# A change to a kernel

A Trainium2 kernel in raw Bass. Each change is traced through the code before it is run; then its result is given, and at the end why.

## The inputs

From the reference program:

~~~python
D_MODEL = 1024
BATCH = 1
SEQ = 256
DEPTH = 1
D_CONV = D_MODEL // 2
D_POOL = D_MODEL // 2
D_SC = D_MODEL // 2
CONV_A_K = 31
SC_K = 3
POOL_WINDOWS = (2, 4, 8, 16)
N_POOL_GROUPS = len(POOL_WINDOWS)
POOL_GROUP_DIM = D_POOL // N_POOL_GROUPS
POOL_OUT_DIM = D_MODEL // N_POOL_GROUPS
MAX_WINDOW = max(POOL_WINDOWS)
N_BRANCH = 3
PROJ_SPLITS = (D_CONV, 2 * D_CONV, 2 * D_CONV + D_POOL, 2 * D_CONV + D_POOL + D_SC,
               2 * D_CONV + D_POOL + 2 * D_SC, 2 * D_CONV + D_POOL + 3 * D_SC)
D_IN_PROJ = 2 * D_CONV + D_POOL + 3 * D_SC + N_BRANCH * D_MODEL
N_MEM = 256
XATTN_HEADS = 4
XATTN_HEAD_DIM = D_MODEL // XATTN_HEADS
MOE_GROUPS = 4
EXPERTS_PER_GROUP = 4
N_EXPERTS = MOE_GROUPS * EXPERTS_PER_GROUP
EXPERT_TOP_K = 2
D_EXPERT = D_MODEL // 4
EPS = 1e-6
DEPTH_2 = 2
N_MIXERS = 2
N_NSA_LAYERS = (DEPTH_2 + 1) // 2
N_DIFF_LAYERS = DEPTH_2 // 2
HEAD_DIM = 64
ROPE_DIM = HEAD_DIM // 4
ROPE_THETA = 500000.0
NSA_HEADS = D_MODEL // HEAD_DIM
def setup_inputs(seed=0):
    out = dict(first_inputs(seed))
    for name, value in second_inputs(seed + 1).items():
        if name != "x":
            out[name + "_2"] = value
    return out
def setup_inputs(seed=0):
    import zlib
    import numpy as np
    out = dict(_drawn_inputs(seed))
    spreads = {}
    factors = {'ln_a_g': 2.955,
     'ln_a_b': 2.871,
     'pool_scale': 4.573,
     'norm_x_g': 8.0,
     'norm_mem_g': 4.842,
     'b_rg': 8.0,
     'b_re': 8.0,
     'norm_f_g': 3.289,
     'ln_mix_g_2': 8.0,
     'ln_mlp_g_2': 2.886,
     'b_ada_2': 2.696,
     'nsa_b_gate_2': 8.0,
     'nsa_q_gain_2': 8.0,
     'nsa_k_gain_2': 8.0,
     'nsa_pe_k_2': 8.0,
     'nsa_pe_v_2': 3.385,
     'diff_q_gain_2': 8.0,
     'diff_k_gain_2': 8.0,
     'diff_lk1_2': 3.752,
     'diff_lq2_2': 8.0,
     'diff_lk2_2': 8.0,
     'diff_subln_g_2': 172.739}
    for name, (base, spread) in spreads.items():
        noise = np.random.default_rng([zlib.crc32(name.encode()), seed]).standard_normal(out[name].shape)
        drawn = base * np.exp(spread * noise) if base else spread * noise
        out[name] = __import__('jax').numpy.asarray(drawn.astype(out[name].dtype))
    for name, factor in factors.items():
        out[name] = (out[name] * factor).astype(out[name].dtype)
    return out
~~~

## The kernel

This version passes the check below. Parts that the changes do not touch are left out, as marked.

~~~python
from contextlib import ExitStack
import numpy as np
import concourse.bass as bass
from concourse import mybir
F32 = mybir.dt.float32
F32R = mybir.dt.float32r
BF16 = mybir.dt.bfloat16
I32 = mybir.dt.int32
ALU = mybir.AluOpType
ACT = mybir.ActivationFunctionType
AXX = mybir.AxisListType.X
P = 128
T = 256
D = 1024
KB = D // P
EPS = 1e-6
RAW = 2
SPL = 4
PE_W = 2048
BANKS = 4
# ... lines 21 to 96 left out
def VEC_SOURCES(a):
    def rows(v):
        return v.rearrange("(b f) -> b f", f=P)
    src = {"mix_g": rows(a["norm_mix_g"][0]), "conv_b": rows(a["conv_a_b"][0]), "ln_g": rows(a["ln_a_g"][0]),
           "ln_b": rows(a["ln_a_b"][0]), "pool_s": rows(a["pool_scale"][0]), "x_g": rows(a["norm_x_g"][0]),
           "mem_g": rows(a["norm_mem_g"][0]), "ffn_g": rows(a["norm_ffn_g"][0]), "f_g": rows(a["norm_f_g"]),
           "mix2_g": a["ln_mix_g_2"].rearrange("l (b f) -> (l b) f", f=P),
           "mlp2_g": a["ln_mlp_g_2"].rearrange("l (b f) -> (l b) f", f=P),
           "conv_c": a["conv_c_w"][0].rearrange("k (b f) -> (k b) f", f=P), "cond": rows(a["c_2"][0]),
           "subln": a["diff_subln_g_2"]}
    out = [(VEC[n], s) for n, s in src.items()]
    out.append((P, a["conv_a_w"][0].rearrange("k (b f) -> (k b) f", f=P)))
    out.append((2 * P, a["b_ada_2"].rearrange("l (b f) -> (l b) f", f=P)))
    out.append((2 * P + 96, a["nsa_pe_k_2"][0].rearrange("(j l) d -> j (l d)", l=2)))
    out.append((2 * P + 112, a["nsa_pe_v_2"][0].rearrange("(j l) d -> j (l d)", l=2)))
    return out
# ... lines 113 to 128 left out
class Chain:
    def __init__(self, eng, sem, turn):
        self.eng, self.sem, self.turn, self.n = eng, sem, turn, 0
    def did(self, ins):
        ins.then_inc(self.sem, 1)
        self.n += 1
    def settle(self):
        self.eng.wait_ge(self.sem, self.turn.at("chain", self.n))
def panel_plan(a):
# ... lines 138 to 167 left out
    for i, name in ((2, "n_ks"), (4, "n_kw"), (0, "n_kc"), (1, "n_vc"), (3, "n_vs"), (5, "n_vw")):
        add(name, [cols(n_in, D + i * HID)])
# ... lines 170 to 178 left out
    add("d_q", [cols(d_in, i * HID) for i in range(4)])
    add("d_k", [cols(d_in, D + i * HID) for i in range(4)])
    add("d_v", [cols(d_in, 2 * D + i * HID) for i in range(4)])
    add("d_o", [cols(a["diff_w_out_2"][0], i * HID) for i in range(4)])
    add("mlp1", mlp(1))
    return plan, first
def fill_plan():
    first, count, at = {}, {}, 0
    for name, n in (("x_t", 4), ("mix_stat", 1), ("vecs", 1), ("a_gate", 2), ("mem_t", 4), ("a_val", 2), ("mem_stat", 1),
                    ("c_x", 2), ("c_c", 2), ("c_b", 2), ("u_pool", 2), ("gates", 12), ("x_k", 4), ("ln_stat", 1), ("x_v", 2), ("lv_stat", 1),
                    ("x_v2", 2), ("c_out", 4), ("a_out", 4), ("pool_out", 4), ("w_o", 4), ("x_stat", 1),
                    ("x_q", 4), ("x_att", 2 * X_HEADS), ("x_o", 4), ("ffn_stat", 1), ("router", 1),
                    ("moe_head", 1), ("gate_rows", 8), ("moe_up0", 1), ("moe", 45), ("f_stat", 1), ("n_stat", 1), ("n_q", 3), ("n_rot0", 1), ("n_q3", 1), ("n_rot1", 1), ("n_ks", 1), ("n_rot2", 1), ("n_kw", 1),
                    ("n_rot3", 1), ("n_kc", 1), ("n_rot4", 1), ("n_sums", 1), ("n_vc", 1), ("n_rot5", 1), ("n_spread", 4),
                    ("cmp_hid_k", 1), ("n_spread2", 2), ("n_vs", 1), ("cmp_hid_v", 1), ("cmp_k", 1), ("n_vw", 1), ("cmp_v", 1),
                    ("n_gate", 1), ("cmp_score", 1), ("n_att", 2 * HEADS), ("n_o", 4), ("m0_stat", 1), ("mlp0", 2 * CHUNKS - 1),
                    ("d_stat", 1), ("d_q", 4), ("d_k", 4), ("d_sums", 1), ("d_v", 2), ("d_spread", 8),
                    ("d_v2", 1), ("d_rope", 4), ("d_v3", 1), ("d_rope2", 4), ("d_att", 2 * DIFF_HEADS), ("s_sums", 1), ("s_spread", 4), ("d_o", 4),
# ... lines 197 to 201 left out
def program(nc, a, out):
    plan, PN = panel_plan(a)
    FL, FL_N = fill_plan()
    ctx = ExitStack()
    with ctx:
        def sb(name, shape, dt=F32):
            return ctx.enter_context(nc.sbuf_tensor(name, shape, dt))
        sems = {}
        NORMS = ("x", "ffn", "f", "n", "m0", "d", "m1")
# ... lines 211 to 220 left out
        def S(name):
            name = shared(name)[0]
            if name not in sems:
                sems[name] = ctx.enter_context(nc.semaphore(name))
            return sems[name]
# ... lines 226 to 228 left out
        x_t = sb("x_t", [P, KB, T])
        h_hi = sb("h_hi", [P, KB, T], F32R)
        h_lo = sb("h_lo", [P, KB, T], F32R)
# ... lines 232 to 236 left out
        ident, ones = const["ident"], const["ones"]
# ... lines 238 to 241 left out
        vec_in = sb("vec_in", [P, 3, P])
        vec = sb("vec", [P, 3, P])
        norm = sb("norm", [P, 3, T])
        stat = sb("stat", [P, 64])
        note = sb("note", [P, 16])
        eps = sb("eps", [P, 1])
# ... lines 248 to 259 left out
        NBLK = 66
        arena = sb("arena", [P, NBLK * T])
        def blk(i, n=1):
            return arena[:, i * T:(i + n) * T].rearrange("p (b t) -> p b t", b=n)
        def flat(i, off, n):
            return arena[:, i * T + off:i * T + off + n]
        ring = ctx.enter_context(nc.psum_tensor("ring", [P, BANKS * 512], F32))
        acc = [ctx.enter_context(nc.psum_tensor(f"acc{i}", [P, 512], F32)) for i in range(4)]
        def bank(f):
            return ring[:, (f % BANKS) * 512:(f % BANKS + 1) * 512]
# ... lines 270 to 272 left out
        def vcol(name, i=0):
            return vec[:, 0, VEC[name] + i:VEC[name] + i + 1]
        X_IN, M_IN, SQ = 0, 8, 16
        GATES, MEM_T, KEYS, A_PAD, SIG, CX, CB, MERGED = 0, 24, 32, 40, 45, 49, 53, 57
# ... lines 277 to 280 left out
        SQX, Q, X_P, X_PT = 40, 48, 0, 4
# ... lines 282 to 319 left out
        D_Q, D_K, D_SQ, D_TMP, D_V, D_SPREAD, D_P, D_PT, D_HEADS = 0, 8, 16, 34, 48, 56, 16, 22, 25
# ... lines 321 to 342 left out
        def mod_fill(l, i):
            step = STEPS - 2 if i >= 12 else 4 * (i // 4) + 2 + (i % 4) // 2
            return (up_fill(step + 1) if l == 0 else chunk_fill(0, step + 1)) + 1 + list(turns_of(step)).index(i)
        def turn_blocks(i):
            return range(3 * i, 3 * i + 3) if i < 12 else range(4 * i - 12, 4 * i - 8)
        def loads(sp, turn):
            sp.dma_start(const["ident"][:], a["k_ident"]).then_inc(S("ident_landed"), 16)
            x_rows = a["x"][0].rearrange("(t p) n -> p t n", p=P)
            sp.dma_start(arena[:, 0:2048].rearrange("p (t n) -> p t n", t=2), x_rows).then_inc(S("x_landed"), 16)
            for p in range(RAW):
                load_panel(sp, turn, p)
            vec_loads(sp, VEC_SOURCES(a)[9:])
            sp.wait_ge(S("vecs_landed"), 16 * N_VEC_DMA)
            m_rows = a["mem"][0].rearrange("(t p) n -> p t n", p=P)
            sp.dma_start(arena[:, 2048:4096].rearrange("p (t n) -> p t n", t=2), m_rows).then_inc(S("mem_landed"), 16)
        def vec_loads(eng, sources):
            for row, src in sources:
                part, at = divmod(row, P)
                eng.dma_start(vec_in[at:at + src.shape[0], part, 0:src.shape[1]], src).then_inc(S("vecs_landed"), 16)
        def load_panel(sp, turn, p):
            if p >= RAW:
                sp.wait_ge(S("panel_split"), turn.at("panel", p - RAW + 1))
            _, k, n = plan[p].shape
            sp.dma_start(raw[p % RAW][:, 0:k * n].rearrange("p (k n) -> p k n", k=k), plan[p])\
              .then_inc(S(f"raw_landed{p % RAW}"), 16)
        def load_loop(sp, turn, p0, per, sources):
            with sp.Fori(0, LOOP_TRIPS) as r:
                turn.reg, turn.step = r, {"panel": per}
                for j in range(per):
                    p = p0 + j
                    sp.wait_ge(S("panel_split"), turn.at("panel", p - RAW + 1))
                    src = sources(j, r)
                    _, k, n = src.shape
                    sp.dma_start(raw[p % RAW][:, 0:k * n].rearrange("p (k n) -> p k n", k=k), src)\
# ... lines 377 to 397 left out
        def drained_wait(eng, f):
            eng.wait_ge(S(f"drained{f % BANKS}"), f // BANKS + 1)
        block = ctx.enter_context(nc.Block())
        @block.sync
        def _(sp):
# ... lines 403 to 415 left out
            for n in range(4):
                c, t = divmod(n, 2)
                drained_wait(sp, FL["out_t"] + n)
                sp.dma_start(out[0][t * P:(t + 1) * P, c * 512:(c + 1) * 512], flat(0, n * 512, 512))\
                  .then_inc(S("stored"), 16)
            sp.wait_ge(S("stored"), 64)
        @block.gpsimd
        def _(pool):
            nc.gpsimd.memset(eps[:], EPS).then_inc(S("pads"), 1)
# ... lines 425 to 446 left out
            for i, name in enumerate(("diff_lq1_2", "diff_lk1_2", "diff_lq2_2", "diff_lk2_2")):
                pool.dma_start(lam_in[:, i, :], a[name].to_broadcast([P, HD])).then_inc(S("small_landed"), 16)
# ... lines 449 to 511 left out
            pool.dma_start(flat(ROPE_C, 0, T).bitcast(I32), a["positions_2"].to_broadcast([P, T])).then_inc(S("pos_landed"), 16)
            pool.wait_ge(*sig("n_ready", KB))
            for at, pe0 in ((Z_K, 96), (Z_V, 112)):
# ... lines 515 to 517 left out
                nc.gpsimd.tensor_copy(pad[:, 0:32:2], vec[:, 2, pe0:pe0 + 16]).then_inc(S("cmp_pads"), 1)
# ... lines 519 to 522 left out
        def _(pe):
            turn = Turn()
            use = {"acc": 0}
            def mm(dst, lhs, rhs, start, stop, **kw):
                return nc.tensor.matmul(dst, lhs, rhs, start=start, stop=stop, **kw)
            def open_fill(f):
                if f >= BANKS:
                    pe.wait_ge(S(f"drained{f % BANKS}"), turn.at("bank", f // BANKS))
            def keep_busy(f, n):
                open_fill(f)
                for _ in range(n):
                    mm(bank(f)[:, 0:T], ident[:], ident[:].unsqueeze(1).to_broadcast([P, 2, P]), True, True)
            def open_panel(p):
                pe.wait_ge(S("panel_split"), turn.at("panel", p + 1))
            def linear(p, f, nk, nb, hi, lo, ready=None, dst=None):
                open_panel(p)
                wh = w_hi[p % SPL][:, 0:nk * nb * P].rearrange("p (k n) -> p k n", k=nk)
                wl = w_lo[p % SPL][:, 0:nk * nb * P].rearrange("p (k n) -> p k n", k=nk)
                for b in range(nb):
                    if b % 2 == 0:
                        open_fill(f + b // 2)
                    o = bank(f + b // 2)[:, (b % 2) * T:(b % 2 + 1) * T]
                    for k in range(nk):
                        if ready and b == 0:
                            ready(k)
                        c = slice(b * P, (b + 1) * P)
                        mm(o, wh[:, k, c], hi(k), k == 0, False)
                        mm(o, wh[:, k, c], lo(k), False, False)
                        last = mm(o, wl[:, k, c], hi(k), False, k == nk - 1)
                last.then_inc(S("panel_done"), 1)
            def linear_first(panels, f, ready):
                for i in range(len(panels)):
                    open_panel(panels[i])
                    open_fill(f + i)
                for k in range(KB):
                    ready(k)
                    for i, p in enumerate(panels):
                        wh = w_hi[p % SPL][:].rearrange("p (k n) -> p k n", k=KB)
                        wl = w_lo[p % SPL][:].rearrange("p (k n) -> p k n", k=KB)
                        for b in range(2):
                            o, c = bank(f + i)[:, b * T:(b + 1) * T], slice(b * P, (b + 1) * P)
                            mm(o, wh[:, k, c], h_hi[:, k, :], k == 0 and b == 0, False, skip_group_check=True)
                            mm(o, wh[:, k, c], h_lo[:, k, :], False, False, skip_group_check=True)
                            last = mm(o, wl[:, k, c], h_hi[:, k, :], False, k == KB - 1, skip_group_check=True)
                        if k == KB - 1:
                            last.then_inc(S("panel_done"), 1)
# ... lines 569 to 592 left out
            def full(name, ready=None, norm=None, split=None, together=2):
                if split is not None:
                    linear_first([PN[name] + i for i in range(together)], FL[name], block_ready(split))
                for i in range(together if split is not None else 0, FL_N[name]):
                    linear(PN[name] + i, FL[name] + i, KB, 2, lambda k: h_hi[:, k, :], lambda k: h_lo[:, k, :],
                           ready if i == 0 else None)
                    if norm and i:
                        stat_pair(norm, i - 1)
                if norm:
                    stat_pair(norm, FL_N[name] - 1)
            def stat_pair(tag, j, src=lambda k: blk(SQX, 8)[:, k]):
                f = FL[tag + "_stat"]
                if j == 0:
                    open_fill(f)
                pe.wait_ge(*sig(tag + "_squared", j + 1))
                for k in (2 * j, 2 * j + 1):
                    last = mm(bank(f)[:, 0:T], ones[:], src(k), k == 0, k == KB - 1)
                if j == KB // 2 - 1:
                    last.then_inc(S(tag + "_summed"), 1)
            def stats(tag, src, sem, n=KB):
                f = FL[tag + "_stat"]
                open_fill(f)
                for k in range(n):
                    if n < KB and k == 0:
                        pe.wait_ge(S(sem), 1)
                    elif n == KB and k % 2 == 0:
                        pe.wait_ge(*sig(sem, k // 2 + 1))
                    last = mm(bank(f)[:, 0:T], ones[:], src(k), k == 0, k == n - 1)
                last.then_inc(S(tag + "_summed"), 1)
            pe.wait_ge(S("ident_landed"), 16)
            def turn_rows(name, at0, sem):
                for i in range(4):
                    f = FL[name] + i
                    open_fill(f)
                    for b in range(2):
                        for t in range(2):
                            src = arena[:, at0 + t * D + (2 * i + b) * P:at0 + t * D + (2 * i + b + 1) * P]
                            last = nc.tensor.transpose(bank(f)[:, b * T + t * P:b * T + (t + 1) * P], src, ident[:])
                    last.then_inc(S(sem), 1)
            keep_busy(FL["x_t"], 4)
            pe.wait_ge(S("x_landed"), 16)
            turn_rows("x_t", 0, "x_turned")
            pe.wait_ge(S("ones_landed"), 16)
            stats("mix", lambda k: blk(SQ + k)[:, 0], "mix_squared")
            keep_busy(FL["vecs"], 4)
            pe.wait_ge(S("vecs_landed"), 16 * N_VEC_DMA)
            pe.wait_ge(S("gains_landed"), 16 * 2 * len(GAIN_ROWS))
            open_fill(FL["vecs"])
            for i, n in enumerate(VEC_PARTS):
                last = nc.tensor.transpose(bank(FL["vecs"])[:, i * P:i * P + n], vec_in[0:n, i, :], ident[0:n, 0:n])
            last.then_inc(S("vecs_turned"), 1)
            keep_busy(FL["a_gate"], 6)
            full("a_gate", split="mix_ready", together=1)
            pe.wait_ge(S("mem_landed"), 16)
            turn_rows("mem_t", 2048, "mem_turned")
            full("a_val")
            stats("mem", lambda k: blk(SQ + k)[:, 0], "mem_squared")
            for name in ("c_x", "c_c", "c_b", "u_pool"):
                full(name)
            pe.wait_ge(S("consts_landed"), 16 * N_CONST_DMA)
            with pe.Fori(0, LOOP_TRIPS) as r:
                turn.reg, turn.step = r, {"panel": 4, "bank": 1}
                for j in range(4):
                    linear(PN["gates"] + j, FL["gates"] + j, KB, 2, lambda k: h_hi[:, k, :], lambda k: h_lo[:, k, :])
                turn.reg = None
            keep_busy(FL["x_k"], 12)
            full("x_k", h_ready("mem_ready"))
            keep_busy(FL["ln_stat"], 5)
            stats("ln", lambda k: blk(SIG, 4)[:, k], "conv_done", n=4)
            for i in range(4):
                linear_rows(PN["x_v"] + i, x_v_fill(i))
                if i == 1:
                    stats("lv", lambda k: blk(CX, 4)[:, k], "conv_squared", n=4)
# ... lines 666 to 719 left out
            def pairs_ready(sem):
                def ready(k):
                    if k % 2 == 0:
                        pe.wait_ge(*sig(sem, k // 2 + 1))
                return ready
# ... lines 725 to 975 left out
            for u in range(HEADS):
# ... lines 977 to 979 left out
                for o, sem in ((0, "n_pt_even"), (1, "n_pt_odd")):
                    if u > 0:
                        pe.wait_ge(S(sem), u)
                    turn_three(acc[2 + o], n_p(u, o)).then_inc(S("n_turned"), 1)
# ... lines 984 to 1026 left out
            def d_scores(h):
                both_scores(d_s_fill(h), blk(D_Q, 8)[:, h, :], blk(D_K, 8)[:, h, :]).then_inc(S("d_scored"), 1)
# ... lines 1029 to 1045 left out
            for h in range(DIFF_HEADS):
# ... lines 1047 to 1054 left out
                turn_three(acc[2 + h % 2], d_p(h, 0)).then_inc(S("d_turned"), 1)
                if h > 0:
                    d_values(h - 1)
                    busy_turn(h + 1, 1)
            d_values(DIFF_HEADS - 1)
            def sq_s_ready(b):
                pe.wait_ge(S("s_squared"), b // 2 + 1)
            row_sums("s_sums", 8, lambda b: blk(SQX, 8)[:, b], sq_s_ready, width=8, table="sum_heads")
            pe.wait_ge(S("s_table_landed"), 16)
            spread("s_spread", 4, "s_inverse", rows=8, table=flat(D_HEADS, 0, 8 * P))
            keep_busy(FL["d_o"], 3)
            full("d_o", pairs_ready("so_ready"), norm="m1")
            mlp(1)
            for n in range(4):
                c, t = divmod(n, 2)
                f = FL["out_t"] + n
                open_fill(f)
                pe.wait_ge(S("mlp_added"), 4 + 2 * (c + 1))
                for j in range(4):
                    last = nc.tensor.transpose(bank(f)[:, j * P:(j + 1) * P], x_t[:, 4 * c + j, t * P:(t + 1) * P], ident[:])
                last.then_inc(S("out_turned"), 1)
        @block.scalar
        def _(act):
            turn = Turn()
            made = {"hi": 0}
            def func(dst, src, fn, **kw):
                return nc.scalar.activation(dst, src, fn, **kw)
            def ahead(p):
                while made["hi"] < min(p + SPL, LIMIT):
                    q = made["hi"]
                    r = q // RAW + 1
                    act.wait_ge(S(f"raw_landed{q % RAW}"), 16 * r if turn.reg is None
                                else turn.reg * (16 * turn.step["panel"] // RAW) + 16 * r)
                    if q >= SPL:
                        act.wait_ge(S("panel_done"), turn.at("panel", q - SPL + 1))
                    n = plan[q].shape[1] * plan[q].shape[2]
                    func(w_hi[q % SPL][:, 0:n], raw[q % RAW][:, 0:n], ACT.Copy).then_inc(S("hi_made"), 1)
                    made["hi"] += 1
            def take(name, i, dst, fn=ACT.Copy, src=None, **kw):
# ... lines 1094 to 1096 left out
                return func(dst, bank(f)[:] if src is None else src, fn, **kw).then_inc(S(f"drained{f % BANKS}"), 1)
            def squares_of(tag, src, sq, ready, before=None):
                for j in range(KB // 2):
                    if before is not None and j < KB // 2:
                        ahead(before + j)
                    ready(j)
                    func(sq[:, 2 * j:2 * j + 2], src[:, 2 * j:2 * j + 2], ACT.Square).then_inc(S(tag + "_squared"), 1)
                func(note[:, 15:16], ones[:, 0:1], ACT.Sqrt)
            def high_parts(tag, hh, src, shift=None):
                for b in range(KB):
                    act.wait_ge(*sig(tag + "_scaled", b + 1))
                    if shift is None:
                        func(hh[:, b, :], src[:, b], ACT.Copy).then_inc(S(tag + "_hi"), 1)
                    else:
                        func(hh[:, b, :], src[:, b], ACT.Identity, bias=shift(b)).then_inc(S(tag + "_hi"), 1)
            def norm_act(tag, ready, shift=None, before=None, behind=None):
                squares_of(tag, x_t[:], blk(SQX, 8), ready, before)
                root(tag)
                if behind is not None:
                    ahead(behind)
                high_parts(tag, h_hi, blk(SQX, 8), shift)
                if before is not None:
                    ahead(before + KB // 2)
            def root_of(f, n, rows=P):
                func(norm[0:rows, 1, :], bank(f)[0:rows, 0:T], ACT.Sqrt, scale=1.0 / n, bias=eps[0:rows])\
                    .then_inc(S(f"drained{f % BANKS}"), 1)
            def root(tag, n=D):
                act.wait_ge(*sig(tag + "_summed", 1))
                root_of(FL[tag + "_stat"], n)
            act.dma_start(const["ones"][:], a["k_ones"]).then_inc(S("ones_landed"), 16)
            vec_loads(act, VEC_SOURCES(a)[:9])
            act.wait_ge(S("pads"), 1)
            func(note[:, 14:15], eps[:], ACT.Square)
            act.wait_ge(S("ones_landed"), 16)
            squares_of("mix", x_t[:], blk(SQ, 8), lambda j: drained_wait(act, FL["x_t"] + j))
            root("mix")
            ahead(1 - SPL)
            ahead(2 - SPL)
            high_parts("mix", h_hi, blk(SQ, 8))
            ahead(0)
            for i in range(2):
                take("a_gate", i, blk(SIG, 4)[:, 2 * i:2 * i + 2], ACT.Sigmoid)
            ahead(PN["a_val"])
            act.wait_ge(S("mix_ready"), KB)
            squares_of("mem", blk(MEM_T, 8), blk(SQ, 8), lambda j: drained_wait(act, FL["mem_t"] + j))
            ahead(PN["a_val"] + 1)
            root("mem")
# ... lines 1144 to 1163 left out
            for j in range(4):
                act.wait_ge(S("mem_scaled"), j + 1)
                func(h_hi[:, 2 * j:2 * j + 2, :], blk(MEM_T, 8)[:, 2 * j:2 * j + 2], ACT.Copy).then_inc(S("mem_hi"), 1)
# ... lines 1167 to 1171 left out
            func(blk(CX, 4), blk(SIG, 4), ACT.Square).then_inc(S("conv_squared"), 1)
# ... lines 1173 to 1184 left out
            for b in range(4):
                act.wait_ge(S("ln_scaled"), b + 1)
                func(blk(CX, 4)[:, b], blk(SIG, 4)[:, b], ACT.Silu, bias=vcol("ln_b", b)).then_inc(S("a_silu"), 1)
# ... lines 1188 to 1190 left out
            func(h_hi[:, 0:4, :], blk(CX, 4), ACT.Copy).then_inc(S("a_hi"), 1)
            act.wait_ge(S("p_done"), 1)
            func(h_hi[:, 4:8, :], u_pad[:, :, 16:16 + T], ACT.Copy).then_inc(S("p_hi"), 1)
            ahead(PN["w_o"])
            for j in range(4):
                act.wait_ge(S("merged"), j + 1)
                func(h_hi[:, 2 * j:2 * j + 2, :], blk(MERGED, 8)[:, 2 * j:2 * j + 2], ACT.Copy).then_inc(S("merged_hi"), 1)
# ... lines 1198 to 1201 left out
            def x_exp(h):
                f = FL["x_att"] + s_fill(h, X_HEADS)
                act.wait_ge(S("x_max"), h + 1)
                for t in range(2):
                    last = func(blk(X_P + 2 * (h % 2), 2)[:, t], bank(f)[:, t * T:(t + 1) * T], ACT.Exp,
                                bias=stat[:, 4 * h + t:4 * h + t + 1], accum_out=stat[:, 4 * h + 2 + t:4 * h + 3 + t])
                last.then_inc(S(f"drained{f % BANKS}"), 1)
            def x_o_hi(h):
                act.wait_ge(S("x_o_done"), h + 1)
                func(h_hi[:, 2 * h:2 * h + 2, :].rearrange("p b t -> p (b t)"), acc[h][:], ACT.Copy).then_inc(S("xo_hi"), 1)
# ... lines 1212 to 1229 left out
            func(cond[:], vec[:, 0, VEC["cond"]:VEC["cond"] + KB], ACT.Silu).then_inc(S("cond_made"), 1)
# ... lines 1231 to 1262 left out
            squares_of("f", x_t[:], blk(SQX, 8), lambda j: act.wait_ge(S("moe_added"), j + 1))
# ... lines 1264 to 1266 left out
            func(norm[:, 1, :], bank(f)[:, 0:T], ACT.Sqrt, scale=1.0 / D, bias=eps_2[:]).then_inc(S(f"drained{f % BANKS}"), 1)
# ... lines 1268 to 1271 left out
            func(norm[:, 0, :], bank(f)[:, 0:T], ACT.Sqrt, scale=1.0 / D, bias=eps[:]).then_inc(S(f"drained{f % BANKS}"), 1)
# ... lines 1273 to 1280 left out
            def squares(src, dst, sem):
                func(dst, src, ACT.Square).then_inc(S(sem), 1)
            def evict(p, f, dst, sq, gain):
                ahead(p)
                act.wait_ge(S("panel_done"), p + 1)
                func(dst, bank(f)[:], ACT.Identity, scale=gain).then_inc(S("n_evicted"), 1)
                func(sq, bank(f)[:].rearrange("p (b t) -> p b t", b=2), ACT.Square).then_inc(S(f"drained{f % BANKS}"), 1)
# ... lines 1288 to 1309 left out
            def compressed(i, name, dst):
# ... lines 1311 to 1315 left out
                func(dst, src if i == 0 else src.rearrange("p (g n) -> p g n", g=4), ACT.Silu,
                     bias=hid_b[:, i:i + 1]).then_inc(S(f"drained{f % BANKS}"), 1)
# ... lines 1318 to 1328 left out
            func(hid_v.rearrange("p (g n) -> p g n", g=4)[:, :, NC:16], const["cmp_mask"][:, 31:32].unsqueeze(1).to_broadcast([P, 4, 1]),
                 ACT.Copy, scale=0.0).then_inc(S("cmp_padded"), 1)
# ... lines 1331 to 1335 left out
            func(k_sq, bank(f)[:, T:T + 60], ACT.Sqrt, scale=1.0 / HD, bias=eps[:]).then_inc(S(f"drained{f % BANKS}"), 1)
# ... lines 1337 to 1342 left out
            def both_exp(f, dst, at):
                for o in range(2):
                    p = dst(o)
                    func(p[:, 0:P], bank(f + o)[:, 0:P], ACT.Exp, bias=stat[:, at + 2 * o:at + 2 * o + 1],
                         accum_out=stat[:, at + 4 + 2 * o:at + 5 + 2 * o])
                    func(p[:, P:3 * P], bank(f + o)[:, P:3 * P], ACT.Exp, bias=stat[:, at + 2 * o + 1:at + 2 * o + 2],
                         accum_out=stat[:, at + 5 + 2 * o:at + 6 + 2 * o]).then_inc(S(f"drained{(f + o) % BANKS}"), 1)
# ... lines 1350 to 1354 left out
            def out_hi(k):
                act.wait_ge(S("n_o_done"), 2 * k + 2)
                func(h_hi[:, 2 * k:2 * k + 2, :].rearrange("p b t -> p (b t)"), acc[k % 2][:], ACT.Copy).then_inc(S("no_hi"), 1)
# ... lines 1358 to 1360 left out
            func(pt_cmp[:, :, 0:P], acc[2][:].rearrange("p (g t) -> p g t", g=4), ACT.Copy).then_inc(S("cmp_pt_even"), 1)
            for u in range(HEADS):
                act.wait_ge(S("n_turned"), 2 * u + 1)
                func(n_pt(u, 0), acc[2][:, 0:3 * P], ACT.Copy).then_inc(S("n_pt_even"), 1)
# ... lines 1365 to 1369 left out
            def mlp(l, before, last_norm=False):
                name = f"mlp{l}"
                norm_act(f"m{l}", lambda j: drained_wait(act, FL[before] + j), shift=lambda b: mods[:, l, 24 + b:25 + b],
                         before=PN[before])
                def chunk_act(c, p):
# ... lines 1375 to 1380 left out
                    func(e_hi[:, s, :].rearrange("p b t -> p (b t)"), hid(c % 2), ACT.Square).then_inc(S("chunk_hi"), 1)
# ... lines 1382 to 1396 left out
            norm_act("d", lambda j: act.wait_ge(S("mlp_added"), j + 1), shift=lambda b: mods[:, 1, b:b + 1],
                     behind=PN["d_q"])
# ... lines 1399 to 1423 left out
            def d_out(k):
                act.wait_ge(S("d_o_done"), 2 * k + 2)
                o = acc[k % 2][:].rearrange("p (b t) -> p b t", b=2)
                func(blk(D_Q + 2 * k, 2), o, ACT.Copy).then_inc(S("d_o_out"), 1)
                func(blk(SQX + 2 * k, 2), o, ACT.Square).then_inc(S("s_squared"), 1)
# ... lines 1429 to 1432 left out
            for h in range(DIFF_HEADS):
                if h % 2 == 0:
                    act.wait_ge(S("d_turned"), h + 1)
                    func(d_pt(h), acc[2][:, 0:3 * P], ACT.Copy).then_inc(S("d_pt_even"), 1)
# ... lines 1437 to 1442 left out
            for j in range(4):
                act.wait_ge(S("s_normed"), j + 1)
                func(h_hi[:, 2 * j:2 * j + 2, :], blk(D_Q + 2 * j, 2), ACT.Copy).then_inc(S("so_hi"), 1)
# ... lines 1446 to 1451 left out
        def _(dve):
# ... lines 1453 to 1456 left out
            def ahead(p):
                while made["lo"] < min(p + SPL, LIMIT):
                    q = made["lo"]
                    dve.wait_ge(S("hi_made"), turn.at("panel", q + 1))
                    n = plan[q].shape[1] * plan[q].shape[2]
                    tt(w_lo[q % SPL][:, 0:n], raw[q % RAW][:, 0:n], w_hi[q % SPL][:, 0:n].bitcast(F32), ALU.subtract)\
                        .then_inc(S("panel_split"), 1)
                    made["lo"] += 1
# ... lines 1465 to 1468 left out
            def drains(ins, f):
                ins.then_inc(S(f"drained{f % BANKS}"), 1)
            def inverse(tag):
                drained_wait(dve, FL[tag + "_stat"])
                chain.did(nc.vector.reciprocal(norm[:, 2, :], norm[:, 1, :]))
# ... lines 1474 to 1477 left out
                    dve.wait_ge(S("panel_done"), p + 1)
            def scaled(tag, src, dst, gain, nb=KB):
                inverse(tag)
                chain.settle()
                for b in range(nb):
                    last = stt(dst(b), src(b), gain(b), norm[:, 2, :], ALU.mult, ALU.mult)
                    if b % 2:
                        last.then_inc(S(tag + "_scaled"), 1)
            def split_norm(tag, gain, shift=None, mid=SQX, row=None):
                if row is None:
                    row = 2
                    inverse(tag)
                chain.settle()
                def low(b):
                    dve.wait_ge(*sig(tag + "_hi", b + 1))
                    if shift is None:
                        last = tt(h_lo[:, b, :], blk(mid, 8)[:, b], h_hi[:, b, :].bitcast(F32), ALU.subtract)
                    else:
                        last = stt(h_lo[:, b, :], blk(mid, 8)[:, b], shift(b), h_hi[:, b, :].bitcast(F32), ALU.add, ALU.subtract)
                    last.then_inc(S(tag + "_ready"), 1)
                for b in range(KB):
                    stt(blk(mid, 8)[:, b], x_t[:, b, :], gain(b), norm[:, row, :], ALU.mult, ALU.mult)\
                        .then_inc(S(tag + "_scaled"), 1)
                    if b == 1:
                        low(0)
                    elif b > 2:
                        low(b - 2)
                low(KB - 2)
                low(KB - 1)
            def lows(src, hi, lo, sem_hi, sem_ready, shift=None, nb=KB):
                for j in range(nb // 2):
                    s = slice(2 * j, 2 * j + 2)
                    dve.wait_ge(*sig(sem_hi, j + 1))
                    if shift is None:
                        tt(lo[:, s, :], src[:, s], hi[:, s, :].bitcast(F32), ALU.subtract).then_inc(S(sem_ready), 1)
                    else:
                        for b in (2 * j, 2 * j + 1):
                            last = stt(lo[:, b, :], src[:, b], shift(b), hi[:, b, :].bitcast(F32), ALU.add, ALU.subtract)
                        last.then_inc(S(sem_ready), 1)
            for i in range(4):
                f = FL["x_t"] + i
                dve.wait_ge(S("x_turned"), i + 1)
                drains(nc.vector.tensor_copy(x_t[:, 2 * i:2 * i + 2, :].rearrange("p b t -> p (b t)"), bank(f)[:]), f)
            inverse("mix")
            ahead(1 - SPL)
            f = FL["vecs"]
            dve.wait_ge(S("vecs_turned"), 1)
            for i, n in enumerate(VEC_PARTS):
                last = nc.vector.tensor_copy(vec[:, i, 0:n], bank(f)[:, i * P:i * P + n])
            drains(last, f)
            drained_wait(dve, FL["vecs"])
            drained_wait(dve, FL["x_t"] + 3)
            split_norm("mix", lambda b: vcol("mix_g", b), mid=SQ, row=2)
            ahead(0)
            for i in range(4):
                f = FL["mem_t"] + i
                dve.wait_ge(S("mem_turned"), i + 1)
                drains(nc.vector.tensor_copy(blk(MEM_T, 8)[:, 2 * i:2 * i + 2].rearrange("p b t -> p (b t)"), bank(f)[:]), f)
            dve.wait_ge(S("pads"), 5)
            for i in range(2):
                f = FL["a_val"] + i
                done("a_val", i)
                drained_wait(dve, FL["a_gate"] + i)
                drains(tt(a_pad[:, 2 * i:2 * i + 2, 30:30 + T], bank(f)[:].rearrange("p (b t) -> p b t", b=2),
                          blk(SIG, 4)[:, 2 * i:2 * i + 2], ALU.mult), f)
            drained_wait(dve, FL["mem_t"] + 3)
            scaled("mem", lambda b: blk(MEM_T + b)[:, 0], lambda b: blk(MEM_T + b)[:, 0], lambda b: vcol("mem_g", b))
            for i in range(2):
# ... lines 1546 to 1548 left out
                drains(tt(c_pad[:, 2 * i:2 * i + 2, 2:2 + T], bank(f)[:].rearrange("p (b t) -> p b t", b=2),
                          blk(CX, 4)[:, 2 * i:2 * i + 2], ALU.mult), f)
            drained_wait(dve, FL["a_val"] + 1)
# ... lines 1552 to 1557 left out
            dve.wait_ge(S("ident_landed"), 16)
# ... lines 1559 to 1580 left out
                    chain.eng.wait_ge(chain.sem, turn.at("chain", chain.n - 3))
# ... lines 1582 to 1602 left out
            nc.vector.tensor_copy(note[:, 0:1], y[:, 3, 0:1]).then_inc(S("conv_done"), 1)
# ... lines 1604 to 1606 left out
            drains(ts(norm[:, 0, :], bank(f)[:, 0:T], 1.0 / 512, None, ALU.mult), f)
            drained_wait(dve, f)
            tt(y, y, norm[:, 0:1, :].to_broadcast([P, 4, T]), ALU.subtract).then_inc(S("conv_centred"), 1)
            ahead(PN["x_v"])
            dve.wait_ge(S("c_hi"), 1)
            tt(e_lo[:], c_pad[:, :, 2:2 + T], e_hi[:].bitcast(F32), ALU.subtract).then_inc(S("c_split"), 1)
# ... lines 1613 to 1615 left out
            for b in range(4):
                stt(y[:, b], y[:, b], vcol("ln_g", b), norm[:, 2, :], ALU.mult, ALU.mult).then_inc(S("ln_scaled"), 1)
            ahead(PN["x_v"] + 3)
            dve.wait_ge(S("a_hi"), 1)
            tt(h_lo[:, 0:4, :], blk(CX, 4), h_hi[:, 0:4, :].bitcast(F32), ALU.subtract).then_inc(S("a_split"), 1)
            dve.wait_ge(S("p_hi"), 1)
            tt(h_lo[:, 4:8, :], u_pad[:, :, 16:16 + T], h_hi[:, 4:8, :].bitcast(F32), ALU.subtract).then_inc(S("p_split"), 1)
            m = blk(MERGED, 8)
            for i in range(4):
# ... lines 1625 to 1627 left out
                drains(tt(g, bank(f)[:], g, ALU.mult), f)
            for i in range(4):
                f = FL["a_out"] + i
                done("a_out", i // 2)
                drains(tt(m[:, 2 * i:2 * i + 2].rearrange("p b t -> p (b t)"), bank(f)[:], flat(GATES, i * 512, 512), ALU.mult), f)
# ... lines 1633 to 1636 left out
            def merged_low(j):
                dve.wait_ge(S("merged_hi"), j + 1)
                s = slice(2 * j, 2 * j + 2)
                tt(h_lo[:, s, :], m[:, s], h_hi[:, s, :].bitcast(F32), ALU.subtract).then_inc(S("merged_ready"), 1)
            dve.wait_ge(S("panel_done"), PN["pool_out"] + 1)
            for i in range(4):
# ... lines 1643 to 1646 left out
                drains(last, f)
# ... lines 1648 to 1655 left out
            def residual(name, scale=None, behind=None):
                for i in range(4):
# ... lines 1658 to 1660 left out
                    if scale is None:
                        drains(tt(xs, bank(f)[:], xs, ALU.add), f)
                    else:
# ... lines 1664 to 1666 left out
                        drains(ins, f)
# ... lines 1668 to 1724 left out
            drains(tt(R(0, 20), bank(f)[:, 0:64].rearrange("p (t n) -> p t n", t=2)[:, :, 0:20],
# ... lines 1726 to 1729 left out
            tt(R(20, 4), R(0, 4), over4(m), ALU.subtract).then_inc(S("group_logits"), 1)
# ... lines 1731 to 1736 left out
            tt(R(32, 4), sel, over4(m), ALU.subtract).then_inc(S("expert_logits"), 1)
# ... lines 1738 to 1754 left out
            def ada(l, n):
                g = 32 * l + n
                land = g // 2 + 1
                dve.wait_ge(S(f"ada_landed{n % 2}"), 16 * land if turn.reg is None
# ... lines 1759 to 1768 left out
            def mod_take(l, step):
                for i in turns_of(step):
# ... lines 1771 to 1774 left out
                    drains(nc.vector.tensor_reduce(dst, bank(f)[:, 0:n * P].rearrange("p (j c) -> p j c", j=n), AXX, ALU.add), f)
            def expert_act(e, p):
# ... lines 1777 to 1779 left out
                row = rows[:, e * T:(e + 1) * T] if turn.reg is None \
                    else rows[:, bass.ds(turn.reg * (LOOP_STEPS * T) + e * T, T)]
                row = row.unsqueeze(1).to_broadcast([P, 2, T])
                up = hid(4)
                drains(tt(up.rearrange("p (b t) -> p b t", b=2), bank(f)[:].rearrange("p (b t) -> p b t", b=2), row,
# ... lines 1785 to 1789 left out
            def expert_lo(e):
                dve.wait_ge(S("act_hi"), turn.at("step", e + 1))
                s = slice(2 * (e % 2), 2 * (e % 2) + 2)
                tt(e_lo[:, s, :].rearrange("p b t -> p (b t)"), hid(2 + e % 2),
                   e_hi[:, s, :].rearrange("p b t -> p (b t)").bitcast(F32), ALU.subtract).then_inc(S("act_split"), 1)
# ... lines 1795 to 1832 left out
            for k in range(4):
                sums_wait(0, k, PN["moe"] + 3 * EXPERTS - 1)
                xs = x_t[:, 2 * k:2 * k + 2, :].rearrange("p b t -> p (b t)")
                tt(xs, acc[k][:], xs, ALU.add).then_inc(S("moe_added"), 1)
# ... lines 1837 to 1841 left out
            nc.vector.tensor_copy(note[:, 4:5], k_scaled[:, 0:1]).then_inc(S("n_gains"), 1)
# ... lines 1843 to 1867 left out
            def head_norm(name, j, view, gain, sem):
# ... lines 1869 to 1872 left out
                drains(last, f)
                drained_wait(dve, f)
            def rope(name, j, src, dst, t, roped):
                f = rope_fill(name, j)
                dve.wait_ge(S("rotated_" + name), j + 1)
                drains(tt(t, bank(f)[:].rearrange("p (b t) -> p b t", b=2), sine, ALU.mult), f)
# ... lines 1879 to 1885 left out
            def norm_n(j):
                f = n_spread_fill(j)
                dve.wait_ge(S("spread_n_spread"), N_ORDER.index(j) + 1)
                scale = bank(f)[:].rearrange("p (b t) -> p b t", b=2)
                for at in ((N_Q + 2 * j, N_QR + 2 * j) if j < 4 else (N_KS + 2 * (j - 4),)):
                    last = tt(blk(at, 2), blk(at, 2), scale, ALU.mult)
                drains(last, f)
# ... lines 1893 to 1896 left out
            nc.vector.reciprocal(norm[0:32, 2, :], norm[0:32, 1, :]).then_inc(S("n_inverse"), 1)
# ... lines 1898 to 1918 left out
            drains(nc.vector.tensor_copy(blk(V_CMP)[:, 0], bank(f)[:, 0:T]), f)
# ... lines 1920 to 1922 left out
            drains(tt(R(0, 48), bank(f)[:, 0:96].rearrange("p (t n) -> p t n", t=2),
                      gate_b[:].unsqueeze(1).to_broadcast([P, 2, 48]), ALU.add), f)
            drained_wait(dve, f)
            nc.vector.tensor_copy(note[:, 3:4], R(0, 1)[:, 0]).then_inc(S("gate_logits"), 1)
# ... lines 1927 to 1949 left out
            drains(last, f)
            drained_wait(dve, f)
            nc.vector.tensor_copy(note[:, 5:6], z[:, 0, 0:1]).then_inc(S("cmp_centred"), 1)
# ... lines 1953 to 1975 left out
            def n_pt_odd(u):
                dve.wait_ge(S("n_turned"), 2 * u + 2)
                nc.vector.tensor_copy(n_pt(u, 1), acc[3][:, 0:3 * P]).then_inc(S("n_pt_odd"), 1)
# ... lines 1979 to 1985 left out
            nc.vector.tensor_copy(pt_cmp[:, :, P:T], acc[3][:].rearrange("p (g t) -> p g t", g=4)).then_inc(S("cmp_pt_odd"), 1)
# ... lines 1987 to 2000 left out
            def mlp(l, before):
# ... lines 2002 to 2009 left out
                def chunk_lo(c):
# ... lines 2011 to 2016 left out
                    tt(e_lo[:, s, :].rearrange("p b t -> p (b t)"), hid(2 + c % 2),
                       e_hi[:, s, :].rearrange("p b t -> p (b t)").bitcast(F32), ALU.subtract).then_inc(S("chunk_split"), 1)
# ... lines 2019 to 2056 left out
            nc.vector.tensor_copy(note[:, 7:8], lam[:, 0:1]).then_inc(S("lam_dots"), 1)
# ... lines 2058 to 2063 left out
            nc.vector.reciprocal(norm[0:32, 2, :], norm[0:32, 1, :]).then_inc(S("d_inverse"), 1)
            ahead(PN["d_v"] + 1)
            chain.settle()
            for j in range(8):
                view = blk(D_Q + 2 * j, 2)
                head_norm("d_spread", j, view, k_scaled[:, j // 4:j // 4 + 1], None)
                nc.vector.tensor_copy(note[:, 8:9], view[:, 0, 0:1]).then_inc(S("d_normed"), 1)
# ... lines 2071 to 2079 left out
            def d_norm(h):
# ... lines 2081 to 2089 left out
                chain.settle()
# ... lines 2091 to 2097 left out
            step(tt(lam[:, 2:3], lam[:, 1:2], lam[:, 0:1], ALU.subtract))
            step(ts(lam[:, 3:4], lam[:, 2:3], LAM_INIT, None, ALU.subtract))
            d_norm(0)
            for h in range(DIFF_HEADS):
                if h + 2 < DIFF_HEADS:
                    d_max(h + 2)
                if h % 2:
                    dve.wait_ge(S("d_turned"), h + 1)
                    nc.vector.tensor_copy(d_pt(h), acc[3][:, 0:3 * P]).then_inc(S("d_pt_odd"), 1)
                if h + 1 < DIFF_HEADS:
                    d_norm(h + 1)
            drained_wait(dve, FL["s_sums"])
            nc.vector.reciprocal(norm[0:8, 2, :], norm[0:8, 1, :]).then_inc(S("s_inverse"), 1)
            dve.wait_ge(S("d_o_out"), 4)
            for j in range(4):
                view = blk(D_Q + 2 * j, 2)
                head_norm("s_spread", j, view, k_scaled[:, 2:3], None)
                nc.vector.tensor_copy(note[:, 9:10], view[:, 0, 0:1]).then_inc(S("s_normed"), 1)
            lows(blk(D_Q, 8), h_hi, h_lo, "so_hi", "so_ready")
            residual("d_o", scale=lambda b: mods[:, 1, 16 + b:17 + b])
            mlp(1, "d_o")
            for n in (0, 2):
                f = FL["out_t"] + n
                dve.wait_ge(S("out_turned"), n + 1)
                drains(nc.vector.tensor_copy(flat(0, n * 512, 512), bank(f)[:]), f)
INPUTS = ["x", "mem", "norm_mix_g", "w_in", "conv_a_w", "conv_a_b", "ln_a_g", "ln_a_b", "w_a_out", "w_pool_grp",
          "pool_scale", "conv_c_w", "w_c_out", "w_o", "norm_x_g", "norm_mem_g", "w_xq", "w_xkv", "w_xo", "norm_ffn_g",
# ... lines 2125 to 2145 left out
~~~

## The check

Each version is built for the chip and then run in the instruction-level simulator with its race detector on. The run must end, and the outputs must be finite and agree with the reference within bounds. A version can fail by a data race, a semaphore race, a deadlock, NaN or inf, wrong values, a read of memory that it has not written, or a refusal by the build. The simulator fills memory that was never written with NaN and refuses most reads of bytes that still belong to an earlier tile. The race detector takes semaphore waits and drains, with what follows from them, as order. Queue order serves between TensorE's matmuls and transposes, except in the row-tile case below; on another engine it does not order a compute instruction's write after an earlier compute instruction's read, whatever the distance. It also counts as data races, when nothing orders them, two engines on one PSUM bank and 32-partition quadrant, reads included; two matmuls from different row tiles of one tiling mode into one bank and quadrant; and two Pool instructions in which different Q7 cores both read or both write the same 16 partitions, the cores being counted from each operand's start partition. A wait on an engine's compute instruction covers its earlier compute instructions. Most reads of SBUF or PSUM bytes last written under another tensor's name are refused, padding included.

## Change 1, to the kernel above

~~~diff
--- before.py
+++ after.py
@@ -184,7 +184,7 @@
     return plan, first
 def fill_plan():
     first, count, at = {}, {}, 0
-    for name, n in (("x_t", 4), ("mix_stat", 1), ("vecs", 1), ("a_gate", 2), ("mem_t", 4), ("a_val", 2), ("mem_stat", 1),
+    for name, n in (("x_t", 4), ("a_gate", 2), ("mem_t", 4), ("a_val", 2), ("mem_stat", 1),
                     ("c_x", 2), ("c_c", 2), ("c_b", 2), ("u_pool", 2), ("gates", 12), ("x_k", 4), ("ln_stat", 1), ("x_v", 2), ("lv_stat", 1),
                     ("x_v2", 2), ("c_out", 4), ("a_out", 4), ("pool_out", 4), ("w_o", 4), ("x_stat", 1),
                     ("x_q", 4), ("x_att", 2 * X_HEADS), ("x_o", 4), ("ffn_stat", 1), ("router", 1),
@@ -348,10 +348,11 @@
         def loads(sp, turn):
             sp.dma_start(const["ident"][:], a["k_ident"]).then_inc(S("ident_landed"), 16)
             x_rows = a["x"][0].rearrange("(t p) n -> p t n", p=P)
-            sp.dma_start(arena[:, 0:2048].rearrange("p (t n) -> p t n", t=2), x_rows).then_inc(S("x_landed"), 16)
+            for t in range(2):
+                sp.dma_start(flat(0, t * D, D), x_rows[:, t, :]).then_inc(S("x_landed"), 16)
+            vec_loads(sp, VEC_SOURCES(a)[9:])
             for p in range(RAW):
                 load_panel(sp, turn, p)
-            vec_loads(sp, VEC_SOURCES(a)[9:])
             sp.wait_ge(S("vecs_landed"), 16 * N_VEC_DMA)
             m_rows = a["mem"][0].rearrange("(t p) n -> p t n", p=P)
             sp.dma_start(arena[:, 2048:4096].rearrange("p (t n) -> p t n", t=2), m_rows).then_inc(S("mem_landed"), 16)
@@ -630,18 +631,19 @@
                             last = nc.tensor.transpose(bank(f)[:, b * T + t * P:b * T + (t + 1) * P], src, ident[:])
                     last.then_inc(S(sem), 1)
             keep_busy(FL["x_t"], 4)
-            pe.wait_ge(S("x_landed"), 16)
+            pe.wait_ge(S("x_landed"), 32)
             turn_rows("x_t", 0, "x_turned")
             pe.wait_ge(S("ones_landed"), 16)
-            stats("mix", lambda k: blk(SQ + k)[:, 0], "mix_squared")
-            keep_busy(FL["vecs"], 4)
+            keep_busy(FL["a_gate"], 5)
+            pe.wait_ge(S("mix_diagonal"), 1)
+            for t in range(2):
+                mm(acc[0][:, t * P:(t + 1) * P], ones[:], blk(MEM_T)[:, 0, t * P:(t + 1) * P], True, True)
             pe.wait_ge(S("vecs_landed"), 16 * N_VEC_DMA)
             pe.wait_ge(S("gains_landed"), 16 * 2 * len(GAIN_ROWS))
-            open_fill(FL["vecs"])
             for i, n in enumerate(VEC_PARTS):
-                last = nc.tensor.transpose(bank(FL["vecs"])[:, i * P:i * P + n], vec_in[0:n, i, :], ident[0:n, 0:n])
+                last = nc.tensor.transpose(acc[1][:, i * P:i * P + n], vec_in[0:n, i, :], ident[0:n, 0:n])
             last.then_inc(S("vecs_turned"), 1)
-            keep_busy(FL["a_gate"], 6)
+            keep_busy(FL["a_gate"], 8)
             full("a_gate", split="mix_ready", together=1)
             pe.wait_ge(S("mem_landed"), 16)
             turn_rows("mem_t", 2048, "mem_turned")
@@ -1126,10 +1128,13 @@
             act.dma_start(const["ones"][:], a["k_ones"]).then_inc(S("ones_landed"), 16)
             vec_loads(act, VEC_SOURCES(a)[:9])
             act.wait_ge(S("pads"), 1)
-            func(note[:, 14:15], eps[:], ACT.Square)
-            act.wait_ge(S("ones_landed"), 16)
-            squares_of("mix", x_t[:], blk(SQ, 8), lambda j: drained_wait(act, FL["x_t"] + j))
-            root("mix")
+            func(note[:, 14:15], eps[:], ACT.Sqrt)
+            for t in range(2):
+                act.wait_ge(S("x_landed"), 16 * (t + 1))
+                last = func(blk(SQ + 4 * t, 4), flat(0, t * D, D).rearrange("p (b t) -> p b t", b=4), ACT.Square, accum_out=stat[:, t:t + 1])
+            last.then_inc(S("mix_squared"), 1)
+            act.wait_ge(S("mix_squared"), 1)
+            func(stat[:, 2:4], stat[:, 0:2], ACT.Sqrt, scale=1.0 / D, bias=eps[:]).then_inc(S("mix_root"), 1)
             ahead(1 - SPL)
             ahead(2 - SPL)
             high_parts("mix", h_hi, blk(SQ, 8))
@@ -1483,7 +1488,7 @@
                     last = stt(dst(b), src(b), gain(b), norm[:, 2, :], ALU.mult, ALU.mult)
                     if b % 2:
                         last.then_inc(S(tag + "_scaled"), 1)
-            def split_norm(tag, gain, shift=None, mid=SQX, row=None):
+            def split_norm(tag, gain, shift=None, mid=SQX, row=None, behind=None):
                 if row is None:
                     row = 2
                     inverse(tag)
@@ -1500,6 +1505,8 @@
                         .then_inc(S(tag + "_scaled"), 1)
                     if b == 1:
                         low(0)
+                        if behind is not None:
+                            behind()
                     elif b > 2:
                         low(b - 2)
                 low(KB - 2)
@@ -1518,16 +1525,19 @@
                 f = FL["x_t"] + i
                 dve.wait_ge(S("x_turned"), i + 1)
                 drains(nc.vector.tensor_copy(x_t[:, 2 * i:2 * i + 2, :].rearrange("p b t -> p (b t)"), bank(f)[:]), f)
-            inverse("mix")
-            ahead(1 - SPL)
-            f = FL["vecs"]
+            dve.wait_ge(S("mix_root"), 1)
+            chain.did(nc.vector.reciprocal(stat[:, 2:4], stat[:, 2:4]))
+            chain.settle()
+            dve.wait_ge(S("ident_landed"), 16)
+            tt(blk(MEM_T).rearrange("p b (t n) -> p (b t) n", t=2), ident[:].unsqueeze(1).to_broadcast([P, 2, P]),
+               stat[:, 2:4].unsqueeze(2).to_broadcast([P, 2, P]), ALU.mult).then_inc(S("mix_diagonal"), 1)
             dve.wait_ge(S("vecs_turned"), 1)
             for i, n in enumerate(VEC_PARTS):
-                last = nc.vector.tensor_copy(vec[:, i, 0:n], bank(f)[:, i * P:i * P + n])
-            drains(last, f)
-            drained_wait(dve, FL["vecs"])
+                last = nc.vector.tensor_copy(vec[:, i, 0:n], acc[1][:, i * P:i * P + n])
+            chain.did(last)
+            chain.did(nc.vector.tensor_copy(norm[:, 2, :], acc[0][:, 0:T]))
             drained_wait(dve, FL["x_t"] + 3)
-            split_norm("mix", lambda b: vcol("mix_g", b), mid=SQ, row=2)
+            split_norm("mix", lambda b: vcol("mix_g", b), mid=SQ, row=2, behind=lambda: ahead(1 - SPL))
             ahead(0)
             for i in range(4):
                 f = FL["mem_t"] + i
~~~

### Trace

1. The hunks, in order.
- `fill_plan`: `mix_stat` and `vecs` go. The fills are now x_t 0-3, a_gate 4-5, mem_t 6-9, a_val 10-11, mem_stat 12, and all later fills move down by two.
- `loads`: x comes in two DMAs into arena columns 0:1024 and 1024:2048, both on `x_landed`. `vec_loads` moves ahead of the panels.
- PE: the x wait becomes 32. `stats("mix")` is replaced by two ones-matmuls on `blk(MEM_T)` into `acc[0]`. The vec transposes go to `acc[1]`. The `keep_busy` calls change.
- ScalarE: two Square activations read raw x and write `blk(SQ)`, with accumulators in `stat[:, 0:2]`. A Sqrt then writes `stat[:, 2:4]`. New semaphore `mix_root`.
- `split_norm`: a `behind` callback after `low(0)`.
- VectorE: reciprocal of `stat[:, 2:4]`, a diagonal into `blk(MEM_T)`, copies from `acc[1]` and `acc[0]`, and `ahead(1 - SPL)` moved into the callback.

2. Fill renumbering. `bank(f)` is f % 4. a_gate 4 is bank 0 and `open_fill(4)` waits `drained0` >= 1, given by VectorE's drain of x_t 0. a_gate 5 is bank 1 and waits `drained1` >= 1, from x_t 1. mem_t 6 and 7 (banks 2, 3) wait for count 1, from x_t 2 and 3. mem_t 8 (bank 0) waits for 2, given by `take("a_gate", 0, ...)`, and mem_t 9 (bank 1) waits for 2, given by the second take. mem_stat 12 is bank 0 and waits for 3, from mem_t 8. Each removed fill lost its drain too: `root("mix")` for one and `drains(last, f)` of vecs for the other. The counts agree.

3. Do the two early `keep_busy(FL["a_gate"], ...)` calls hit a bank that another engine is reading? They write bank 0 after `drained0` >= 1, so VectorE's copy out of it is complete. ScalarE reads bank 0 only in the a_gate take. The a_gate matmuls start with `k == 0 and b == 0`, which clears the whole bank's bits, so the filler leaves no sum. Closed.

4. Loads. For t = 0: `sp.dma_start(flat(0, 0, 1024), x_rows[:, 0, :]).then_inc(S("x_landed"), 16)`. For t = 1 the same into columns 1024:2048, issued directly behind it. Nothing on the sync queue waits between them, so both are in flight together. PE waits for 32, the full total of both DMAs, so `turn_rows` has both halves. That side closes.

5. ScalarE's side of the same semaphore. Its loop runs `act.wait_ge(S("x_landed"), 16 * (t + 1))`: 16 on the first trip, then a Square of `flat(0, 0, 1024)`; 32 on the second, then a Square of `flat(0, 1024, 1024)`. Can 16 be reached without the first DMA being complete? The Trainium skill's DMA page says that a DMA's completion is up to 16 separate +1 increments, one per SDMA engine, finishing independently. It warns that two DMAs in flight on one semaphore let a wait pass on the second's early completions. With 128 partitions, k is 16 for each. A count of 16 can therefore be, for instance, 12 from the first and 4 from the second, with four engines' partitions of the first half not landed.

6. Does anything else order ScalarE behind the first x DMA? Before the loop it issues its own DMAs and waits `pads` >= 1, which Pool signals after memsets and which does not concern x. The old path, `drained_wait(act, FL["x_t"] + j)`, led through VectorE, PE and `x_landed`, and is gone. Both DMAs share the sync queue, but DMA queue order does not order completion. So the wait at 16 is one that different increments can meet, and it is the only guard of the first Square. The second wait, at 32, is sound. By contrast, `load_panel` uses `raw_landed{p % RAW}`, one semaphore per slot, and `vecs_landed` is awaited only at its total. This suspicion stands.

7. `vec_loads` moved ahead. It writes `vec_in` and increments `vecs_landed`, whose waits on sync and PE are both for `16 * N_VEC_DMA`. Panels 0 and 1 have no wait in `load_panel`. No cycle comes from the move.

8. Statistics. `stat[:, 0:2]` gets sums of squares over 1024 columns for token t * 128 + p. ScalarE waits `mix_squared` >= 1, carried by the later Square, before the Sqrt reads them. `eps` is covered by `pads`. VectorE waits `mix_root`, takes the reciprocal in place, and `chain.settle()` precedes the diagonal. Operand shapes are all [128, 2, 128]. Ones times the diagonal gives every output row the inverse root of column n, so `acc[0][:, 0:256]` holds what `norm[:, 2, :]` needs. The second start=True clears bits and not data, and the two matmuls name disjoint columns.

9. `acc[0]` and `acc[1]` readiness. VectorE waits only `vecs_turned`, on the last transpose; the `acc[0]` matmuls precede it on PE, and matmuls complete in program order. `ones` is covered on PE by `ones_landed`. The three transposes need at most 384 columns of 512. VectorE's copies are followed by `chain.did`, and `split_norm` settles the chain before using `vec` and `norm`. Closed.

10. Buffer reuse. `blk(MEM_T)` is block 24, columns 6144:6400, clear of x (0:2048), mem input (2048:4096) and SQ (4096:6144). Its later overwrite by VectorE waits `mem_turned`, a later PE instruction than the diagonal's reader. SQ was written by ScalarE's Squares; VectorE's `stt` into it comes after `mix_root`, which covers them. ScalarE lost its `ones_landed` wait, yet its next printed read of `ones` follows `mix_ready`, and VectorE got there through `vecs_turned`, after PE's `ones_landed`.

11. Could `behind` deadlock? VectorE at b = 1 runs `low(0)`, waiting `mix_hi` for block 0. ScalarE gives it after `ahead(1 - SPL)` and `ahead(2 - SPL)`, which need only `raw_landed0` and `raw_landed1`. Then `ahead(1 - SPL)` splits panel 0 after `hi_made` >= 1. PE's `open_panel(0)` then passes. No wait points back.

12. Ranking. The arithmetic, banks, reuse and queues close. What remains is ScalarE's first wait on `x_landed` at 16 with two unordered DMAs feeding the semaphore. It is met near the start and needs no rare schedule for a detector to see it. The unfinished first half could also be named a data race on arena columns 0:1024, but the cause is the ambiguous count, so a semaphore race is the forecast.

Verdict before the run: it fails with a semaphore race (chance of passing: 6 in 100).

### Result

The version failed with a semaphore race.

~~~text
SemaphoreRace: Activation (I-8850) waits for semaphore $101 x_landed >= 16, which can be met by SP (I-53) (incremented it to 16) and also by SP (I-54) (incremented it to 32): on hardware the wait may pass after either.
~~~

## Trying a fix

Steps 5 and 6 found this fault: Activation's wait for `x_landed` >= 16 (I-8850) can be met by SP's I-53 or I-54. Each load needs its own semaphore. None is spare, so `mix_root` gives way to a second count of `mix_squared`.

~~~diff
--- before.py
+++ after.py
@@ -350,5 +350,5 @@
             x_rows = a["x"][0].rearrange("(t p) n -> p t n", p=P)
             for t in range(2):
-                sp.dma_start(flat(0, t * D, D), x_rows[:, t, :]).then_inc(S("x_landed"), 16)
+                sp.dma_start(flat(0, t * D, D), x_rows[:, t, :]).then_inc(S(f"half_landed{t}"), 16)
             vec_loads(sp, VEC_SOURCES(a)[9:])
             for p in range(RAW):
@@ -632,5 +632,6 @@
                     last.then_inc(S(sem), 1)
             keep_busy(FL["x_t"], 4)
-            pe.wait_ge(S("x_landed"), 32)
+            for t in range(2):
+                pe.wait_ge(S(f"half_landed{t}"), 16)
             turn_rows("x_t", 0, "x_turned")
             pe.wait_ge(S("ones_landed"), 16)
@@ -1131,9 +1132,9 @@
             func(note[:, 14:15], eps[:], ACT.Sqrt)
             for t in range(2):
-                act.wait_ge(S("x_landed"), 16 * (t + 1))
+                act.wait_ge(S(f"half_landed{t}"), 16)
                 last = func(blk(SQ + 4 * t, 4), flat(0, t * D, D).rearrange("p (b t) -> p b t", b=4), ACT.Square, accum_out=stat[:, t:t + 1])
             last.then_inc(S("mix_squared"), 1)
             act.wait_ge(S("mix_squared"), 1)
-            func(stat[:, 2:4], stat[:, 0:2], ACT.Sqrt, scale=1.0 / D, bias=eps[:]).then_inc(S("mix_root"), 1)
+            func(stat[:, 2:4], stat[:, 0:2], ACT.Sqrt, scale=1.0 / D, bias=eps[:]).then_inc(S("mix_squared"), 1)
             ahead(1 - SPL)
             ahead(2 - SPL)
@@ -1526,5 +1527,5 @@
                 dve.wait_ge(S("x_turned"), i + 1)
                 drains(nc.vector.tensor_copy(x_t[:, 2 * i:2 * i + 2, :].rearrange("p b t -> p (b t)"), bank(f)[:]), f)
-            dve.wait_ge(S("mix_root"), 1)
+            dve.wait_ge(S("mix_squared"), 2)
             chain.did(nc.vector.reciprocal(stat[:, 2:4], stat[:, 2:4]))
             chain.settle()
~~~

Each half's wait for 16 now counts one DMA alone. The semaphore total equals the failing version's: one is added for x and `mix_root` goes. ScalarE waits `mix_squared` >= 1 before issuing the Sqrt that raises it to 2, so that increment is ordered after the wait, and VectorE's wait for 2 needs both. The remaining risk is a left-out wait on a renamed semaphore or a fault in the new statistics path that the first one hid. Chance of passing: 88 in 100.

The patched version passed the check.

The run bears out that a semaphore for each half removes the race and that `mix_squared` can carry the Square's and the Sqrt's counts. "Each load needs its own semaphore" is too strict: a wait for 32 before the first Square, or a second load issued only after the first has been awaited, would also be sound, though with less overlap. The run used the simulator; the patched version was not run on a chip. The patch cures the fault, keeps both loads in flight and gives up no part of the change. "None is spare" rests on left-out lines, and no printed run tests it. No hunk was tested alone.

## Why change 1 failed

The rule is that a wait which different unordered increments can meet is a race. The hardware reason is the one that step 5 takes from the Trainium skill's DMA page. Before the change x came in one DMA, and ScalarE squared `x_t` after `drained_wait(act, FL["x_t"] + j)`, an order that ran through VectorE and PE to the whole landing.

A chip could be harmed too, by that page's account of stale reads with a shared semaphore; this kernel was not run there.

The trace in hindsight. The forecast was right. Step 5 decided it, with step 6 removing any other guard; both match the message. Step 3 is false in "ScalarE reads bank 0 only in the a_gate take": `root("mem")` reads mem_stat, fill 12, which is also bank 0. Its conclusion survives, since that read comes after the early filler matmuls. The first result settled only the `x_landed` doubt. The patched version keeps the diagonal through `acc[0]`, the renumbered fills and the moved `ahead`, and passed with all of them together. Step 2 counted fills only to 12; later ones rest partly on left-out lines.

To carry over. When one DMA is split into several on the same semaphore, check every wait below the full total: unless each DMA is awaited before the next is issued, a partial count does not show which one has landed.
